# A change to a kernel

A Trainium2 kernel in Tile. Each change is traced through the code before it is run; then its result is given, and at the end why.

## The inputs

From the reference program:

~~~python
D_MODEL = 1024
BATCH = 1
SEQ = 256
DEPTH = 2
CTX_LEN = 256
GRID_W = 64
NORM_EPS = 1e-6
GDN_HEADS = 8
GDN_HEAD_DIM = 128
GDN_WIDTH = GDN_HEADS * GDN_HEAD_DIM
GDN_CHUNK = 64
QKV_CONV = 5
CMLP_GROUPS = 4
CMLP_CHUNK = 128
CMLP_WIDTH = 512
CMLP_GROUP_DIM = CMLP_WIDTH // CMLP_GROUPS
POOL_WINDOWS = (2, 4, 8, 16)
POOL_GROUPS = 4
POOL_WIDTH = 512
POOL_GROUP_DIM = POOL_WIDTH // POOL_GROUPS
N_BRANCH = 3
IN_SIZES = (GDN_WIDTH, GDN_WIDTH, GDN_WIDTH, GDN_WIDTH, 2 * GDN_HEADS, 2 * GDN_HEADS,
            CMLP_WIDTH, CMLP_WIDTH, POOL_WIDTH, N_BRANCH * D_MODEL)
IN_COLS = sum(IN_SIZES)
N_EXPERTS = 16
EXPERT_FF = 1024
EC_CAPACITY = 2
kernel_name = 'hybrid_gdn_cmlp_pool_ecmoe_dit'
~~~

The reference program's inputs, by name, type and shape:

~~~text
x: float32 [1, 256, 1024]
c: float32 [1, 1024]
ctx: float32 [1, 256, 1024]
c_ctx: float32 [1024]
w_ada: float32 [2, 1024, 6144]
b_ada: float32 [2, 6144]
norm1_w: float32 [2, 1024]
norm2_w: float32 [2, 1024]
w_in: float32 [2, 1024, 8736]
qkv_conv_w: float32 [2, 5, 3072]
gdn_a_log: float32 [2, 2, 8]
gdn_dt_bias: float32 [2, 2, 8]
gdn_norm_w: float32 [2, 128]
cmlp_ln_w: float32 [2, 512]
cmlp_ln_b: float32 [2, 512]
cmlp_w_s: float32 [2, 4, 128, 128]
cmlp_b_s: float32 [2, 4, 128]
pool_w: float32 [2, 4, 128, 128]
pool_scale: float32 [2, 512]
w_br_a: float32 [2, 1024, 1024]
w_br_b: float32 [2, 512, 1024]
w_br_c: float32 [2, 512, 1024]
w_out: float32 [2, 1024, 1024]
w_router: float32 [2, 1024, 16]
w_gate: float32 [2, 16, 1024, 1024]
w_up: float32 [2, 16, 1024, 1024]
w_down: float32 [2, 16, 1024, 1024]
final_norm_w: float32 [1024]
~~~

## The kernel

This version passes the check below. Parts that the changes do not touch are left out, as marked.

~~~python
import numpy as np
import concourse.bass as bass
from concourse import mybir
F32 = mybir.dt.float32
F32R = mybir.dt.float32r
U32 = mybir.dt.uint32
I32 = mybir.dt.int32
AF = mybir.ActivationFunctionType
ALU = mybir.AluOpType
AX = mybir.AxisListType
PSUM = bass.MemoryType.PSUM
DRAM = bass.MemoryType.DRAM
D = 1024
EPS = 1e-6
NH = 8
WINDOWS = (2, 4, 8, 16)
NE = 16
CAP = 32
BIG = 1e30
COL_Q, COL_K, COL_V, COL_Z = 0, 1024, 2048, 3072
COL_AB = 4096
COL_U, COL_VG, COL_P = 4128, 4640, 5152
COL_G = 5664
LEVELS = (1, 2, 4, 8, 16)
C_ID, C_ONE, C_CUM, C_NB, C_NM, C_IC, C_PX, C_IOTA, C_PCOL = 0, 128, 256, 512, 768, 1088, 1120, 1632, 1888
C_LEN = 1890
# ... lines 27 to 51 left out
        same = (r // (2 * b)) == (q // (2 * b))
# ... lines 53 to 62 left out
def _col_tiles(w):
    l, k, c = w.shape
    t = w.reshape(l, k // 512, 4, 128, c // 256, 256).transpose(0, 4, 1, 3, 2, 5)
    return np.ascontiguousarray(t).reshape(l, c // 256, k // 512, 128, 1024)
def _in_tiles(w):
    l = w.shape[0]
    ab = w[:, :, COL_AB:COL_AB + 32].reshape(l, 8, 128, 32).transpose(0, 2, 1, 3)
    return _col_tiles(np.concatenate([w[:, :, :COL_AB], w[:, :, COL_AB + 32:]], axis=2)), np.ascontiguousarray(ab)
def _ada_tiles(w):
    l = w.shape[0]
    t = w.reshape(l, 8, 128, 3, 2, 1024).transpose(0, 3, 4, 1, 2, 5)
    first = w[:, :, 0:2048].reshape(l, 8, 128, 2, 2, 512).transpose(0, 4, 1, 2, 3, 5).reshape(l, 2, 8, 128, 1024)
    return np.ascontiguousarray(np.concatenate([first[:, None], t[:, 1:]], axis=1))
def _expert_tiles(w):
    l, e = w.shape[:2]
    return np.ascontiguousarray(w.reshape(l, e, 4, 2, 128, D).transpose(0, 1, 2, 4, 3, 5)).reshape(l, e, 4, 128, 2 * D)
# ... lines 79 to 108 left out
PAGE = 2048
PAGES = 25
UNIT = 32
class Tl:
    def __init__(s, prog, shape, dt, space, name, lim):
        s.prog, s.shape, s.dt, s.space, s.name, s.lim = prog, list(shape), dt, space, name, lim
        n = 1
        for d in shape[1:]:
            n *= d
        s.n = n
        s.size = -(-n // UNIT) * UNIT
        s.addr, s.alive, s.left, s.first, s.last = None, False, 0, None, None
        s.writes, s.reads, s.pe = [], [], None
# ... lines 122 to 137 left out
class Page:
    def __init__(s, i, dt, cls=None):
        s.i, s.dt, s.cls, s.tile = i, dt, cls, None
    def real(s, prog):
        if s.tile is None:
            s.tile = prog.pool.tile([128, PAGE], s.dt, tag=f"page{s.i}", bufs=1, name=f"page{s.i}")
        return s.tile
class View:
    def __init__(s, tile, chain=()):
        s.tile, s.chain = tile, chain
    def __getitem__(s, i):
        return View(s.tile, s.chain + ((0, i),))
    def rearrange(s, pat, /, **kw):
        return View(s.tile, s.chain + ((1, pat, kw),))
    def bitcast(s, dt):
        return View(s.tile, s.chain + ((2, dt),))
    def to_broadcast(s, sh):
        return View(s.tile, s.chain + ((3, sh),))
    def rows(s, off, dims):
        return View(s.tile, s.chain + ((4, off, dims),))
    def ap(s, addr):
# ... lines 159 to 171 left out
    def real(s):
        return s.ap(s.tile.addr)
# ... lines 174 to 176 left out
    def __init__(s, prog, eng):
        s.prog, s.eng = prog, eng
    def __getattr__(s, fn):
        return lambda *a, **k: s.prog.record(s.eng, fn, a, k)
# ... lines 181 to 197 left out
class Prog:
    def __init__(s, nc, pool, banks, limits):
        s.nc, s.pool, s.banks = nc, pool, banks
        s.probe = Page(0, F32).real(s)
        s.ops, s.bias, s.gate, s.win, s.limits = [], 0, 0, limits["window"], limits
        s.tensor, s.vector, s.scalar, s.gpsimd = (Eng(s, (e,)) for e in ("pe", "dve", "act", "pool"))
        s.sync = Eng(s, ("dma",))
        s.ad = Eng(s, ("act", "dve"))
        s.av = Eng(s, ("act", "dve"))
    def tile(s, shape, dt=F32, name="", lim=None):
        return View(Tl(s, shape, dt, "sbuf", name, lim))
    def bank(s, name="", lim="ps"):
        return View(Tl(s, [128, 512], F32, "psum", name, lim))
    def dram(s, ap, name=""):
        t = Tl(s, list(ap.shape), F32, "dram", name, None)
        t.addr = ap
        return View(t)
# ... lines 215 to 218 left out
        op.succ, op.tiles, op.deps = [], {}, set()
# ... lines 220 to 269 left out
        def free(ap):
            n = 1
            for d in tuple(ap.shape)[1:]:
                n *= d
            return n
        def views():
            for v in list(op.a) + list(op.k.values()):
                if not isinstance(v, View) and hasattr(v, "shape") and hasattr(v, "ap"):
                    yield v
# ... lines 279 to 307 left out
    def order(s):
# ... lines 309 to 311 left out
        N = len(ops)
# ... lines 313 to 321 left out
        use = lambda t: ([("ps", 1)] if t.space == "psum" else [("sb", t.size)]) + (
            [(t.lim, 1)] if t.lim in s.limits else [])
        tiles = []
# ... lines 325 to 404 left out
        def release(t):
            t.alive = False
            for r, z in use(t):
                prof[r][front[0]:t.last + 1] -= z
            give(t, t.addr)
# ... lines 410 to 421 left out
        same = {"pe": 0.0, "act": 155.0, "dve": 130.0, "pool": 105.0, "dma": 1000.0}
# ... lines 423 to 427 left out
        def backlog(o, x):
            return sum(ops[y[1]].cost[o] for y in ready[o] if y < x and len(ops[y[1]].eng) == 1 and not started[y[1]])
# ... lines 430 to 539 left out
    def emit(s, out):
        eng = {"pe": s.nc.tensor, "act": s.nc.scalar, "dve": s.nc.vector, "pool": s.nc.gpsimd, "dma": s.nc.sync}
        r = lambda v: v.real() if isinstance(v, View) else v
        for op in out:
            a, k, fn = [r(v) for v in op.a], {n: r(v) for n, v in op.k.items()}, op.fn
            if fn == "copy":
                fn = "tensor_copy"
                if op.on == "act":
                    a, fn = a + [AF.Copy], "activation"
            if fn == "scale":
                if op.on == "act":
                    fn, a, k = "activation", a[:2] + [AF.Copy], dict(scale=a[2])
                else:
                    fn, a, k = "tensor_scalar", a + [None], dict(op0=ALU.mult)
            if fn == "affine":
                if op.on == "act":
                    fn, a, k = "activation", a[:2] + [AF.Identity], dict(scale=a[2], bias=a[3])
                else:
                    fn, k = "tensor_scalar", dict(op0=ALU.mult, op1=ALU.add)
            op.inst = getattr(eng[op.on], fn)(*a, **k)
ROOMY = 8
CREDIT, REFILL, START = 320.0, 256 / 3700.0, 250.0
XAT = (3, 7)
CALLS = (-3, -1)
EAT = 8
EARLY = 2
FIRST = -600
SPLIT = (0, 0)
LAST = (1, 0)
GATE = 3
LATE = 300
ORDER = ((), (0,1), (2,3), ())
FILL = (1,)
TURNS = ("bsbspbsbsbpbpbpb", "sspssp")
ROOM = dict(w=0, wa=0)
EVERY = (0.7, 1.0)
NY = 1
WIN = (2000, 1200, 5000)
class Mix:
    def __init__(s, l, k, full):
        s.l, s.k, s.full = l, k, full
        s.off, s.qoff = 256 * k, 256 * k if l == 0 else 0
        s.ya = [None] * 4
class Net:
    def __init__(s, tc, t, out, dbg=None):
        s.tc, s.t, s.out = tc, t, out
    def act(s, out, in_, func, **kw):
        s.nc.scalar.activation(out, in_, func, **kw)
    def tt(s, out, a, b, op, eng=None):
        (eng or s.nc.vector).tensor_tensor(out, a, b, op=op)
    def mm(s, out, lhsT, rhs, start, stop, chk=True):
        s.nc.tensor.matmul(out, lhsT, rhs, start=start, stop=stop, skip_group_check=not chk)
    def bc_rows(s, ap, off, dims):
        if isinstance(ap, View):
            return ap.rows(off, dims)
        return bass.AP(tensor=ap.tensor, offset=ap.offset + off, ap=[[0, 128]] + dims)
    def mod_rows(s, l, k, c):
        return s.modd[l][c // 2].rows((64 * (c % 2) + k) * 512, [[32 * 512, 2], [1, 512]])
    def bank(s, name):
        return s.p.bank(name)
    def rsqrt(s, out, x, shape):
        V = s.nc.vector
        y = s.p.tile([128] + shape, F32, name="rq")
        p = s.p.tile([128] + shape, F32, name="rq")
        V.tensor_scalar(out.bitcast(I32), x.bitcast(I32), -0.5, float(0x5f3759df), op0=ALU.mult, op1=ALU.add)
        for _ in range(2):
            s.tt(y, out, out, ALU.mult)
            s.tt(y, y, x, ALU.mult)
            V.tensor_scalar(p, y, 0.375, -1.25, op0=ALU.mult, op1=ALU.add)
            s.tt(p, p, y, ALU.mult)
            V.scalar_tensor_tensor(out, p, 1.875, out, op0=ALU.add, op1=ALU.mult)
    def rms_scale(s, out, ss):
        v = s.p.tile([128, 2], F32, name="rm")
        s.nc.vector.tensor_scalar(v, ss, 1.0 / D, EPS, op0=ALU.mult, op1=ALU.add)
        s.rsqrt(out, v, [2])
    def run(s):
        tc, t = s.tc, s.t
        limits = dict(w=3, hi=4, wa=4, wi=16, we=18, fill=0.94, window=800, spare=0, clock=4096 / 1.2, share=0.5, room=ROOM)
        with tc.tile_pool(name="sb", bufs=1) as sb, tc.tile_pool(name="ps", bufs=1, space=PSUM) as ps, \
                tc.tile_pool(name="dram", bufs=1, space=DRAM) as dp, tc.manual_schedule():
            banks = [ps.tile([128, 512], F32, name=f"bank{i}") for i in range(8)]
            s.p = s.nc = Prog(tc.nc, sb, banks, limits)
            s.modd = [[s.p.dram(dp.tile([128, 512], F32, name=f"mod{l}{g}")) for g in range(3)] for l in range(2)]
            s.rowsd = [[s.p.dram(dp.tile([48, 256], F32, name=f"rows{l}{k}")) for k in range(2)] for l in range(2)]
            s.record()
            s.p.emit(s.p.order())
    def record(s):
        nc, t, p = s.nc, s.t, s.p
        craw = p.tile([128, 8, 2], F32, name="craw")
        nc.sync.dma_start(craw, t["cs"])
        s.cst = p.tile([128, C_LEN], F32, name="cst")
        nc.sync.dma_start(s.cst[:, 0:C_CUM], t["cst"][:, 0:C_CUM])
        c = s.cst
        s.ident = c[:, C_ID:C_ID + 128]
# ... lines 634 to 639 left out
        s.iota = c[:, C_IOTA:C_IOTA + 256]
        s.pcol = c[:, C_PCOL:C_PCOL + 2]
        s.cs32 = p.tile([128, 8, 32], F32, name="cs32")
        nc.vector.memset(s.cs32, 0.0)
        cth = p.tile([128, 8, 2], F32, name="cth")
        s.act(cth, craw, AF.Tanh, scale=0.5)
        nc.vector.tensor_scalar(cth, cth, 0.5, 0.5, op0=ALU.mult, op1=ALU.add)
        s.tt(s.cs32[:, :, 0:2], cth, craw, ALU.mult)
        s.sel4 = p.tile([4, 4, 32], F32, name="sel4")
        nc.vector.tensor_copy(s.sel4, s.ident[0:4, 0:4, None].to_broadcast([4, 4, 32]))
        s.xs = [None, None]
        s.rows = [t["ctx"], t["x"]]
        s.xin = [p.tile([128, 2, D], F32, name="xin") for _ in range(2)]
        s.small = {}
        for n, sh in (("n1", [128, 2, 8]), ("conv", [128, 2, 24, 5]), ("psc", [128, 2, 4]), ("wr", [128, 2, 8, 16]),
                      ("alog", [128, 2, 16]), ("dtb", [128, 2, 16]), ("gnw", [128, 2])):
            s.small[n] = p.tile(sh, F32, name="sm_" + n)
        nc.sync.dma_start(s.small["n1"], t["n1"])
        s.A1 = p.tile([128, 2, 2, 8], F32, name="A1")
        s.B1 = p.tile([128, 2, 2, 8], F32, name="B1")
        s.later, s.calls, s.halves, s.shT, s.shw = [], 0, 0, {}, {}
        s.selA = p.tile([128, 2, 2], F32, name="selA")
        i4 = s.ident.rearrange("p (h a r) -> p h a r", h=2, a=2)
        s.tt(s.selA, i4[:, 0, :, 0:2], i4[:, 1, :, 0:2], ALU.add)
        for n, _ in enumerate(s.ada_in(0)):
            if n == EAT:
                s.mark = len(p.ops)
            if n in XAT:
                k = XAT.index(n)
                nc.sync.dma_start(s.xin[k], s.rows[k].rearrange("(t p) d -> p t d", p=128))
        p.bias = LATE
        nc.sync.dma_start(s.cst[:, C_CUM:C_LEN], t["cst"][:, C_CUM:C_LEN])
        for n in ("conv", "psc", "wr", "gnw"):
            nc.sync.dma_start(s.small[n], t[n])
        for n, w in (("alog", 16), ("dtb", 16)):
            nc.sync.dma_start(s.small[n], s.bc_rows(t[n], 0, [[w, 2], [1, w]]))
        p.bias = 0
        s.wr = p.tile([128, 2, 8, 32], F32, name="wr32")
        nc.gpsimd.memset(s.wr, 0.0)
        nc.vector.tensor_copy(s.wr[:, :, :, 0:16], s.small["wr"])
        nc.vector.tensor_scalar(s.small["gnw"], s.small["gnw"], 0.5, None, op0=ALU.mult)
        for l in range(2):
            s.layer(l)
    def pump(s, every):
        s.calls += every
        while s.later and s.calls >= 1:
            s.calls -= 1
            win, s.p.win = s.p.win, 10 ** 9
            if next(s.later[0], None) is None:
                s.later.pop(0)
            s.p.win = win
    def flush(s):
        while s.later:
            s.pump(1)
    def layer(s, l):
# ... lines 695 to 697 left out
        ms = (c, x)
        p.win = WIN[0]
        s.hh = [p.tile([128, 2, 512], F32R, name="hh") for _ in range(4)]
        s.hl = [p.tile([128, 2, 512], F32R, name="hl") for _ in range(4)]
        if l == 0:
            hs = [s.norm_T(m, *s.norm(m)) for m in ms]
        else:
            ns = [s.norm(m) for m in ms]
            hs = [s.norm_T(m, *a) for m, a in zip(ms, ns)]
        for m, h32 in zip(ms, hs):
            s.start(m, h32)
        s.later.append(s.ada(l, ((1, (0, 1)), (2, (0,) if LAST[l] else (0, 1)))))
        if l == 0:
            s.later.append(s.ada_in(1))
        s.every, s.calls = EVERY[l], CALLS[l]
        s.gdn(l, ms, s.side(l, ms))
        s.flush()
        r = s.moe_start(l, (0, 1) if l == 0 else (1,))
# ... lines 716 to 727 left out
    def ada(s, l, parts):
        nc, t = s.nc, s.t
        for g, halves in parts:
            ps = s.bank("ada")
            js = [j for a in halves for j in (2 * a, 2 * a + 1)]
            for k2 in range(4):
                ws = {}
                for kt in (2 * k2, 2 * k2 + 1):
                    for a in halves:
                        w = s.p.tile([128, 2, 512], F32, name="wada", lim="wa")
                        nc.sync.dma_start(w.rearrange("p a b -> p (a b)"), t["w_ada"][l, g, a, kt])
                        ws[kt, a] = w
                if k2 == 0:
                    b = s.p.tile([4, 512], F32, name="bada")
                    nc.sync.dma_start(b, t["b_ada"][l, g * 2048:g * 2048 + 2048].rearrange("(j c) -> j c", j=4))
                    for j in js:
                        s.mm(ps[32 * j:32 * j + 32, :], s.sel4[:, j, :], b, True, False)
                for kt in (2 * k2, 2 * k2 + 1):
                    for j in js:
                        s.mm(ps[32 * j:32 * j + 32, :], s.cs32[:, kt, :], ws[kt, j // 2][:, j % 2, :], False, kt == 7)
                yield 1
                yield 1
            mr = s.p.tile([128, 512], F32, name="mr")
            r = slice(32 * js[0], 32 * js[-1] + 32)
            s.p.av.copy(mr[r, :], ps[r, :])
            nc.sync.dma_start(s.modd[l][g][r, :], mr[r, :])
            if g == 1:
                s.shift(l, mr)
    def shift(s, l, mr):
# ... lines 757 to 761 left out
        s.shT[l] = s.p.tile([128, 2, 8], F32, name="shT")
# ... lines 763 to 768 left out
        part = s.p.tile([128, 2], F32, name="shp")
# ... lines 770 to 773 left out
        s.shw[l] = s.p.tile([128, 2, 16], F32, name="shw")
        nc.vector.tensor_copy(s.shw[l], out[:, 0:64].rearrange("p (r e) -> p r e", r=2)[:, :, 0:16])
    def ada_in(s, l):
        nc, t = s.nc, s.t
        for hf in range(2):
            ps = s.bank("ada")
            for kt in range(8):
                w = s.p.tile([128, 2, 512], F32, name="wada", lim="wi" if l == 0 else "wa")
                nc.sync.dma_start(w.rearrange("p a b -> p (a b)"), t["w_ada"][l, 0, hf, kt])
                if kt == 0:
                    b = s.p.tile([2, 512], F32, name="bada")
# ... lines 785 to 791 left out
            mr = s.p.tile([128, 512], F32, name="mr")
# ... lines 793 to 802 left out
    def wsplit(s, src):
# ... lines 804 to 808 left out
        w = s.p.tile([128, 4, 256], F32, name="w", lim="w")
        nc.sync.dma_start(w.rearrange("p k c -> p (k c)"), src)
        hl = s.p.tile([128, 2, 4, 256], F32R, name="hl", lim="hi")
# ... lines 812 to 817 left out
        s.p.bias = 0
        return hi, lo
    def block(s, x, kt):
        return x[kt] if len(x[0].tile.shape) == 2 else x[kt // 2][:, kt % 2, :]
    def proj(s, src, rng, xh=None, xl=None):
# ... lines 823 to 833 left out
        for u in range(n // 256):
            ps = s.bank("pj")
            v, bl = (ps[:, None, :], (u,)) if n == 512 else (ps.rearrange("p (b c) -> p b c", b=2), (0, 1))
            ops = [(b, 4 * kh + k, k, a, wt, xt) for kh, a in order for b in bl for k in range(4)
                   for wt, xt in ((w[kh][0], xh), (w[kh][0], xl), (w[kh][1], xh))]
            for z, (b, kt, k, a, wt, xt) in enumerate(ops):
                s.mm(v[:, b - bl[0], a[0]:a[1]], wt[:, k, 128 * b:128 * b + 128],
                     s.block(xt, kt)[:, rng.start + a[0]:rng.start + a[1]], z == 0, z == len(ops) - 1, chk=False)
            units.append((v, slice(bl[0], bl[-1] + 1)))
        return units
    def proj_tok(s, src, offs, xh=None, xl=None):
# ... lines 845 to 848 left out
        for o in offs:
            v = s.bank("pj").rearrange("p (b c) -> p b c", b=2)
            ops = [(i, 4 * kh + k, k, wt, xt) for kh, (hi, lo) in enumerate(w) for i in range(2) for k in range(4)
                   for wt, xt in ((hi, xh), (hi, xl), (lo, xh))]
            for z, (i, kt, k, wt, xt) in enumerate(ops):
                s.mm(v[:, i, :], xt[kt // 2][:, kt % 2, o + 128 * i:o + 128 * i + 128], wt[:, k, :], z == 0,
                     z == len(ops) - 1, chk=False)
            out.append(v)
        return out
    def start(s, m, h32):
        m.cl = s.p.tile([128, 2, 8, 16], F32, name="cl")
        s.decays(m.l, m.k, h32, m.cl)
    def gdn(s, l, ms, side):
        p = s.p
        Y, X = [], []
        for r in range(NY):
            Y.append(p.tile([128, 2, 8, 128], F32, name="Y"))
            s.nc.gpsimd.memset(Y[r], 0.0)
            X.append(p.tile([128, 2, 8, 32], F32, name="X64"))
            s.nc.gpsimd.memset(X[r], 0.0)
        full = [m for m in ms if m.full]
        qkv, zs = {}, {}
        def keys():
            for j in range(4):
                qkv[j] = {}
                yield from s.heads_in(l, j, ms, qkv[j])
                for z in ORDER[j]:
                    zs[z] = s.heads_z(l, z, full)
                    yield 1
        import itertools
        work = itertools.chain(keys(), side)
        take = lambda n: [next(work, None) for _ in range(n)]
        take(3)
        sol = {}
        for _ in s.heads_solve(ms, 0, qkv[0], Y[0], X[0], sol):
            take(FILL[0])
        for j in range(4):
            p.win = WIN[1]
            o, now, sol = {}, sol, {}
            while j < 3 and len(qkv.get(j + 1, ())) < len(ms):
                take(1)
            scan = s.scans(ms, j, qkv[j], now, o)
            solve = s.heads_solve(ms, j + 1, qkv[j + 1], Y[(j + 1) % NY], X[(j + 1) % NY], sol) if j < 3 else iter(())
            for c in TURNS[j > 2]:
                if c == "p":
                    take(1)
                else:
                    next(scan if c == "s" else solve, None)
            for g in (scan, solve):
                for _ in g:
                    pass
            while j not in zs:
                take(1)
            for i, m in enumerate(full):
                s.heads_out(m, j, o[m.k], qkv[j][m.k][4], zs[j][i])
        p.win = WIN[2]
        for _ in work:
            pass
    def norm(s, m):
        nc, l, k = s.nc, m.l, m.k
        x = s.xin[k] if l == 0 else s.p.tile([128, 2, D], F32, name="xin")
        ss = s.p.tile([128, 2], F32, name="ss")
        xr = x if l == 0 else s.xs[k]
        h32 = s.p.tile([128, 8, 256], F32, name="h32")
        n = 1 if l == 0 else 2
        part = ss[:, :, None] if n == 1 else s.p.tile([128, 2, n], F32, name="ssh")
        w = D // n
        for i in range(2):
            for h in range(n):
                s.act(h32.rearrange("p a b -> p (a b)")[:, 1024 * i + w * h:1024 * i + w * h + w], xr[:, i, w * h:w * h + w],
                      AF.Square, accum_out=part[:, i, h:h + 1])
        if n > 1:
            nc.vector.reduce_sum(ss, part, axis=AX.X)
        rs = s.p.tile([128, 2], F32, name="rstd")
        s.rms_scale(rs, ss)
        return x, xr, h32, rs
    def norm_T(s, m, x, xr, h32, rs):
        nc, l, k = s.nc, m.l, m.k
        for i in range(2):
            s.p.ad.scale(x[:, i, :], xr[:, i, :], rs[:, i:i + 1])
        ts = slice(m.off, m.off + 256)
        for kk in range(4):
            ps = s.bank("hT").rearrange("p (a b) -> p a b", a=2)
            for a in range(2):
                for i in range(2):
                    kt = 2 * kk + a
                    nc.tensor.transpose(ps[:, a, 128 * i:128 * i + 128], x[:, i, 128 * kt:128 * kt + 128], s.ident)
            for a in range(2):
                kt = 2 * kk + a
                s.p.ad.affine(h32[:, kt, :], ps[:, a, :], s.A1[:, l, k, kt:kt + 1], s.B1[:, l, k, kt:kt + 1])
            s.p.av.copy(s.hh[kk][:, :, ts], h32[:, 2 * kk:2 * kk + 2, :])
            s.tt(s.hl[kk][:, :, ts], h32[:, 2 * kk:2 * kk + 2, :], s.hh[kk].bitcast(F32)[:, :, ts], ALU.subtract,
                 nc.vector)
        return h32
    def decays(s, l, k, h32, cl):
        nc = s.nc
        V = nc.vector
        w = s.p.tile([128, 8, 32], F32, name="wab")
# ... lines 947 to 949 left out
        T = lambda n: s.p.tile([128, 2, 16], F32, name=n)
# ... lines 951 to 977 left out
        ea = s.p.tile([128, 16], F32, name="ea")
        s.act(ea, s.small["alog"][:, l, :], AF.Exp)
        V.tensor_scalar(ea, ea, -1.0, None, op0=ALU.mult)
        g = s.p.tile([128, 2, 16], F32, name="g")
# ... lines 982 to 1000 left out
        rw = s.p.tile([128, 256], F32, name="rw")
        V.tensor_copy(rw[0:48, :], tp[0:48, 0:256])
        nc.sync.dma_start(s.rowsd[l][k], rw[0:48, :])
    def cols32(s, name, ws, xs):
        ps = s.bank(name + "g")
        for r in range(2):
            for g in range(4):
                s.mm(ps[32 * g:32 * g + 32, 0:256], ws[4 * r + g], xs[4 * r + g], r == 0, r == 1)
        part = s.p.tile([128, 256], F32, name=name + "p")
        s.p.av.copy(part, ps[:, 0:256])
        out = s.bank(name)
        for i in range(2):
            s.mm(out[:, 32 * i:32 * i + 32], part[:, 128 * i:128 * i + 128], s.identc, True, True)
        return out
    def conv_silu(s, l, units, blk, out):
        cw = s.small["conv"]
        eng = s.nc.vector
        for v, bs in units:
            nb, n = (bs.stop - bs.start, out.tile.shape[2])
            raw = s.p.tile([128, nb, n], F32, name="raw")
            s.act(raw, v, AF.Copy)
            for b in range(nb):
                st = lambda a: a.rearrange("p (s t) -> p s t", t=256)
                acc, c, x = s.p.tile([128, n], F32, name="acc"), cw[:, l, blk + bs.start + b, :], st(raw[:, b, :])
# ... lines 1025 to 1033 left out
    def to_tokens(s, src, off, name):
        ps = s.bank(name).rearrange("p (t h c) -> p t h c", t=2, h=2)
        for i in range(2):
            for h in range(2):
                s.nc.tensor.transpose(ps[:, i, h, :], src[:, h, off + 128 * i:off + 128 * i + 128], s.ident)
        return ps
    def norms(s, src, n):
        S = n // 256
        q2 = s.p.tile([128, 2, n], F32, name="q2")
# ... lines 1043 to 1049 left out
        part = s.p.tile([128, 128 * S], F32, name="ssp")
# ... lines 1051 to 1054 left out
        out = s.p.tile([128, S, 2, 2], F32, name="ssq")
# ... lines 1056 to 1058 left out
    def win(s, l, first, block):
        return s.t["w_in"][l, (first - 32 * (first > COL_AB)) // 256 + block]
    def heads_in(s, l, j, ms, out):
# ... lines 1062 to 1064 left out
        kf = s.p.tile([128, 2, 512], F32, name="kf")
# ... lines 1066 to 1068 left out
        vf = s.p.tile([128, 2, 512], F32, name="vf")
        s.conv_silu(l, s.proj(col(COL_V), al), 16 + 2 * j, vf)
        vts = []
        for m in ms:
            vts.append(s.p.tile([128, 2, 2, 128], F32, name="vt"))
            s.act(vts[-1], s.to_tokens(vf, m.off, "vp"), AF.Copy)
        yield 1
        qT = s.p.tile([128, 2, qs.stop - qs.start], F32, name="qT")
        s.conv_silu(l, s.proj(col(COL_Q), qs), 2 * j, qT)
        sq = s.norms(qT, qs.stop - qs.start)
# ... lines 1079 to 1081 left out
    def keys(s, m, kf):
        nc = s.nc
        kp = s.to_tokens(kf, m.off, "kp")
        ss = s.p.tile([128, 2, 2], F32, name="ssk")
        for i in range(2):
            for h in range(2):
                sq = s.p.tile([128, 128], F32, name="sq")
                s.act(sq, kp[:, i, h, :], AF.Square, accum_out=ss[:, i, h:h + 1])
        rk = s.p.tile([128, 2, 2], F32, name="rk")
        nc.vector.tensor_scalar(ss, ss, 4.0 * EPS, None, op0=ALU.add)
        s.rsqrt(rk, ss, [2, 2])
        kt = s.p.tile([128, 2, 2, 128], F32, name="kt")
        for i in range(2):
            for h in range(2):
                s.p.ad.scale(kt[:, i, h, :], kp[:, i, h, :], rk[:, i, h:h + 1])
        kps = s.bank("kTp").rearrange("p (h c) -> p h c", h=2)
        for i in range(2):
            for h in range(2):
                nc.tensor.transpose(kps[:, h, 128 * i:128 * i + 128], kt[:, i, h, :], s.ident)
        kT = s.p.tile([128, 2, 256], F32, name="kT")
        s.act(kT, kps, AF.Copy)
        return kt, kT
    def scans(s, ms, j, qkv, sol, o):
        S = None
        for m in ms:
            box = []
            for _ in s.heads_scan(m, j, qkv[m.k], sol[m.k], S, box):
                yield 1
            o[m.k], S = box
    def heads_solve(s, ms, j, qkv, Y, XF, out):
        MT = [s.p.tile([128, 8, 128], F32, name="MT") for d in range(2)]
        part = {}
        for z, m in enumerate(ms):
            part[m.k] = s.products(m, j, qkv[m.k], [a[:, 4 * z:4 * z + 4, :] for a in MT])
            yield 1
        yield from s.inverse(MT, Y, XF)
        out.update({m.k: (Y[:, :, 4 * z:4 * z + 4, :],) + part[m.k] for z, m in enumerate(ms)})
    def products(s, m, j, qkv, MT):
        nc, l, k, full, cl = s.nc, m.l, m.k, m.full, m.cl
        B4 = [128, 2, 2, 128]
        kt, kT, vt, qT, _ = qkv
        col = s.col(cl, j)
        attn = qt = None
        if full:
            attn = s.p.tile([128, 2, 2, 2, 128], F32, name="attn")
            qt = s.p.tile([128, 2, 2, 2, 128], F32, name="qt")
        for i in range(2):
            ts = slice(128 * i, 128 * i + 128)
            E, Eb = s.p.tile(B4, F32, name="E"), s.p.tile(B4, F32, name="Eb")
# ... lines 1131 to 1149 left out
        return attn, qt
    def col(s, cl, j):
        return lambda i, kind: cl[:, i, kind, 4 * j:4 * j + 4].rearrange("p (d h) -> p d h", d=2)
    def heads_scan(s, m, j, qkv, sol, S, out):
        nc, k, full, cl = s.nc, m.k, m.full, m.cl
        V = nc.vector
        B4 = [128, 2, 2, 128]
        kt, kT, vt, _, _ = qkv
# ... lines 1158 to 1160 left out
        if full:
            o = s.p.tile(B4, F32, name="o")
        for n in range(2):
            vb = s.p.tile(B4, F32, name="vb")
            kd = s.p.tile(B4, F32, name="kd")
# ... lines 1166 to 1186 left out
            vn = s.p.tile(B4, F32, name="vn")
# ... lines 1188 to 1207 left out
            S2 = s.p.tile(B4, F32, name="S")
# ... lines 1209 to 1217 left out
            S = S2
            yield 1
        out += [o, S]
    def heads_z(s, l, j, ms):
        B4 = [128, 2, 2, 128]
        out = []
        for zv in s.proj_tok(s.win(l, COL_Z, j), [m.off for m in ms]):
            zv = zv.rearrange("p t (h c) -> p t h c", h=2)
            zs = s.p.tile(B4, F32, name="zs")
            s.act(zs, zv, AF.Tanh, scale=0.5)
            s.nc.vector.scalar_tensor_tensor(zs, zs, 1.0, zv, op0=ALU.add, op1=ALU.mult)
            out.append(zs)
        return out
    def heads_out(s, m, j, o, sq4, zs):
        nc = s.nc
        V = nc.vector
        B4 = [128, 2, 2, 128]
        so = s.p.tile([128, 2, 2], F32, name="so")
        for i in range(2):
            for h in range(2):
                s.act(s.p.tile([128, 128], F32, name="osq"), o[:, i, h, :], AF.Square, accum_out=so[:, i, h:h + 1])
        V.scalar_tensor_tensor(so, so, 1.0 / 128, sq4, op0=ALU.mult, op1=ALU.add)
        ro = s.p.tile([128, 2, 2], F32, name="ro")
# ... lines 1241 to 1244 left out
        yp = s.bank("yp").rearrange("p (h c) -> p h c", h=2)
# ... lines 1246 to 1248 left out
        m.ya[j] = s.p.tile([128, 2, 256], F32, name="ya")
        s.act(m.ya[j], yp, AF.Copy, scale=s.small["gnw"][:, m.l:m.l + 1])
    def inverse(s, MT, Y, XF):
        nc = s.nc
        V = nc.vector
        C4 = [128, 2, 8, 32]
        Q = [slice(32 * q, 32 * q + 32) for q in range(4)]
        flat = lambda a: a.rearrange("p d u c -> p (d u c)")
        units = [(d, u) for d in range(2) for u in range(8)]
        def c4(name):
            return s.bank(name).rearrange("p (d u c) -> p d u c", d=2, u=8)
        YT = s.p.tile(C4, F32, name="Yc")
# ... lines 1261 to 1266 left out
        X = s.p.tile(C4, F32, name="Xc")
        V.transpose(flat(X), flat(YT))
        for lv in range(1, 5):
# ... lines 1270 to 1273 left out
            Pn = s.p.tile(C4, F32, name="Pn")
# ... lines 1275 to 1279 left out
            X2 = s.p.tile(C4, F32, name="Xc")
            s.tt(flat(X2), flat(X), flat(qq), ALU.add)
            X = X2
            YT = s.p.tile(C4, F32, name="Yc")
# ... lines 1284 to 1295 left out
        Pn = s.p.tile([128, 8, 32], F32, name="P32")
# ... lines 1297 to 1302 left out
        yc = s.p.tile([128, 8, 32], F32, name="Y32")
# ... lines 1304 to 1311 left out
        H = (slice(0, 64), slice(64, 128))
# ... lines 1313 to 1316 left out
        Pn = s.p.tile([128, 8, 64], F32, name="P64")
# ... lines 1318 to 1325 left out
    def chunk_mlp(s, l, ms, rng, yb):
        nc, t = s.nc, s.t
        V = nc.vector
        lnw = s.p.tile([128, 512], F32, name="lnw")
        nc.sync.dma_start(lnw, s.bc_rows(t["lnw"], 512 * l, [[1, 512]]))
        lnb = s.p.tile([128, 512], F32, name="lnb")
        nc.sync.dma_start(lnb, s.bc_rows(t["lnb"], 512 * l, [[1, 512]]))
        wsb = s.p.tile([128, 4, 128], F32, name="wsb")
        nc.sync.dma_start(wsb, t["ws"][:, l])
        bsb = s.p.tile([128, 512], F32, name="bsb")
        nc.sync.dma_start(bsb, s.bc_rows(t["bs"], 512 * l, [[1, 512]]))
        vgs = [s.p.tile([128, 2, 512], F32, name="vg") for m in ms]
# ... lines 1338 to 1341 left out
        for vg in vgs:
            mv = s.p.tile([128, 2, 2], F32, name="mv")
            for i in range(2):
                bn = s.p.tile([128, 6], F32, name="bn")
                V.bn_stats(bn, vg[:, i, :])
                V.bn_aggr(mv[:, i, :], bn)
            rs = s.p.tile([128, 2], F32, name="lnr")
            ve = s.p.tile([128, 2], F32, name="ve")
# ... lines 1350 to 1355 left out
        for c in range(2):
            ug = s.p.tile([128, 2, rng.stop - rng.start], F32, name="ug")
# ... lines 1358 to 1360 left out
            for z, vg in enumerate(vgs):
# ... lines 1362 to 1366 left out
                mx = s.p.tile([128, 2, 2, 128], F32, name="mx")
# ... lines 1368 to 1371 left out
    def pooling(s, l, ms, yc):
        nc, t = s.nc, s.t
        pwb = s.p.tile([128, 4, 128], F32, name="pwb")
        nc.sync.dma_start(pwb, t["pw"][:, l])
        pts = [s.p.tile([128, 2, 512], F32, name="pt") for m in ms]
# ... lines 1377 to 1380 left out
        for z, (m, p) in enumerate(zip(ms, pts)):
            for c in range(2):
                if m.k == 0:
                    pm = s.p.tile([128, 2, 2, 256], F32, name="pm")
# ... lines 1385 to 1395 left out
                pl = s.p.tile([128, 2, 256], F32, name="pl")
# ... lines 1397 to 1402 left out
    def split_x(s, src, name):
        hi, lo = [], []
        if src[0].tile.n > 512:
            src = [x[:, b, :] for x in src for b in range(2)]
        for x in src:
            sh = [128, 512] if x.tile.n > 512 else list(x.tile.shape)
            hi.append(s.p.tile(sh, F32R, name=name + "h"))
            lo.append(s.p.tile(sh, F32R, name=name + "l"))
            s.p.av.copy(hi[-1], x)
            s.tt(lo[-1], x, hi[-1].bitcast(F32), ALU.subtract)
        return hi, lo
    def side(s, l, ms):
        t, V = s.t, s.nc.vector
        ms = [m for m in ms if m.full]
# ... lines 1417 to 1420 left out
        new = lambda name: s.p.tile([128, 2, n], F32, name=name)
# ... lines 1422 to 1448 left out
    def merge(s, m):
        l, k, nc, t = m.l, m.k, s.nc, s.t
        V = nc.vector
        if s.xs[k] is None:
            s.xs[k] = s.p.tile([128, 2, D], F32, name="xs")
            nc.sync.dma_start(s.xs[k], s.rows[k].rearrange("(t p) d -> p t d", p=128))
        x = s.xs[k]
        row = lambda name, ap: (lambda r: (nc.sync.dma_start(r, ap), r)[1])(s.p.tile([128, D], F32, name=name))
# ... lines 1457 to 1460 left out
        m.h = s.p.tile([128, 2, D], F32, name="h2")
        m.ss = s.p.tile([128, 2, 4], F32, name="ss2")
# ... lines 1463 to 1465 left out
        for c in range(4):
# ... lines 1467 to 1469 left out
            y = s.p.tile([128, 2, 256], F32, name="mgs")
# ... lines 1471 to 1473 left out
        for c in range(4):
# ... lines 1475 to 1478 left out
            tm = s.p.tile([128, 2, 256], F32, name="tm")
            s.tt(tm, v, g1[:, None, cs].to_broadcast([128, 2, 256]), ALU.mult)
            s.tt(x[:, :, cs], x[:, :, cs], tm, ALU.add)
            sq = s.p.tile([128, 2, 256], F32, name="sq2")
# ... lines 1483 to 1485 left out
            if c == 2:
                s.act(s.p.tile([128, 1], F32, name="warm"), m.ss[:, 0, 0:1], AF.Exp, scale=0.0)
            hT = s.p.tile([128, 2, 256], F32, name="h2T")
# ... lines 1489 to 1495 left out
    def route(s, m, XT, so):
        nc, t, l, k, h = s.nc, s.t, m.l, m.k, m.h
        V, G = nc.vector, nc.gpsimd
        if True:
            ss = s.p.tile([128, 2], F32, name="ss3")
            V.reduce_sum(ss, m.ss, axis=AX.X)
            rs = s.p.tile([128, 2], F32, name="rs2")
            s.rms_scale(rs, ss)
            lp = s.cols32("lg", [s.wr[:, l, kt, :] for kt in range(8)], [m.hT[kt // 2][:, kt % 2, :] for kt in range(8)])
            lg = s.p.tile([128, 2, 16], F32, name="lgs")
            for i in range(2):
                V.scalar_tensor_tensor(lg[:, i, :], lp[:, 32 * i:32 * i + 16], rs[:, i:i + 1], s.shw[l][:, k, :], op0=ALU.mult, op1=ALU.add)
            hh = [s.p.tile([128, D], F32R, name="h2h") for _ in range(2)]
            hl = [s.p.tile([128, D], F32R, name="h2l") for _ in range(2)]
            mx = s.p.tile([128, 2], F32, name="mx")
            V.reduce_max(mx, lg, axis=AX.X)
            V.tensor_scalar(mx, mx, -1.0, None, op0=ALU.mult)
            af = s.p.tile([128, 2, 16], F32, name="af")
            sm = s.p.tile([128, 2], F32, name="sm")
# ... lines 1515 to 1521 left out
            aT = s.p.tile([16, 2, 256], F32, name="aT")
            V.tensor_copy(aT[:, 0, :], tp[0:16, 0:256])
            tw = s.p.tile([16, CAP], F32, name="tw")
            ti = s.p.tile([16, CAP], U32, name="ti")
# ... lines 1526 to 1532 left out
            tf = s.p.tile([16, CAP], F32, name="tf")
            V.tensor_copy(tf, ti)
            for i in range(2):
                for z in range(2):
                    e = slice(512 * z, 512 * z + 512)
                    s.act(h[:, i, e], h[:, i, e], AF.Copy, scale=rs[:, i:i + 1])
                    s.act(hh[i][:, e], h[:, i, e], AF.Copy)
                    s.tt(hl[i][:, e], h[:, i, e], hh[i][:, e].bitcast(F32), ALU.subtract, G)
            bd = s.p.tile([16, NE, CAP], F32R, name="bd")
            s.tt(bd, tf[:, None, :].to_broadcast([16, NE, CAP]),
                 s.ident[0:16, 0:16, None].to_broadcast([16, NE, CAP]), ALU.mult)
            onesr = s.p.tile([16, 128], F32R, name="onesr")
            s.p.win = 60
# ... lines 1546 to 1549 left out
            P = s.p.tile([128, 2, NE * CAP], F32R, name="P")
            for i in range(2):
                V.tensor_scalar(P[:, i, :], ip, s.pcol[:, i:i + 1], None, op0=ALU.is_equal)
            cp = s.bank("colT")
            for q in range(4):
                r = slice(32 * q, 32 * q + 32)
                s.mm(cp[r, 0:4], tf, s.ident[0:16, q:16:4], True, True)
                s.mm(cp[r, 4:8], tw, s.ident[0:16, q:16:4], True, True)
            ct = s.p.tile([128, 8], F32, name="ct")
            s.act(ct, cp[:, 0:8], AF.Copy)
            PT = s.p.tile([128, 4, 256], F32, name=f"PT{k}")
            for g in range(4):
                G.tensor_scalar(PT[:, g, :], s.iota, ct[:, g:g + 1], ct[:, 4 + g:5 + g], op0=ALU.is_equal, op1=ALU.mult)
            for kt in range(8):
                xp = s.bank("xg")
                ks = slice(128 * kt, 128 * kt + 128)
                for i in range(2):
                    s.mm(xp, hh[i][:, ks], P[:, i, :], i == 0, False)
                    s.mm(xp, hl[i][:, ks], P[:, i, :], False, i == 1)
                xv = xp.rearrange("p (e c) -> p e c", e=NE)
                sh = s.shT[l][:, k, kt:kt + 1]
                if kt % 2:
                    s.act(XT[kt][:, :, so:so + CAP], xv, AF.Identity, bias=sh)
                else:
                    V.tensor_scalar(XT[kt][:, :, so:so + CAP], xv, sh, None, op0=ALU.add)
        return PT
    def moe_start(s, l, streams):
        n = len(streams)
        XT = [s.p.tile([128, NE, CAP * n], F32, name="XT") for _ in range(8)]
        return dict(l=l, streams=streams, XT=XT, PT=[], g2=[])
    def moe_route(s, r, m):
        l, k = m.l, m.k
        r["PT"].append(s.route(m, r["XT"], CAP * len(r["PT"])))
    def moe(s, r):
        nc, t = s.nc, s.t
        l, streams, XT, PT, g2 = r["l"], r["streams"], r["XT"], r["PT"], r["g2"]
        n = len(streams)
        ns = CAP * n
        xs = [s.xs[k] for k in streams]
        last = l == 1
        for k in streams:
            g = s.p.tile([128, D], F32, name=f"g2{k}")
            s.nc.sync.dma_start(g, s.mod_rows(l, k, 5))
            g2.append(g)
        for e in range(NE):
            s.expert(l, e, n, ns, XT, g2)
            if e % 4 == 3:
                for z, k in enumerate(streams):
                    for i in range(2):
                        for dh in range(2):
                            ds = slice(512 * dh, 512 * dh + 512)
                            cb = s.bank("cmb")
                            s.mm(cb, PT[z][:, e // 4, 128 * i:128 * i + 128], s.yst[z][:, ds], True, True)
                            s.tt(xs[z][:, i, ds], xs[z][:, i, ds], cb, ALU.add)
        if last:
            s.final(xs[0])
    def final(s, x):
        nc = s.nc
        fw = s.p.tile([128, D], F32, name="fw")
        nc.sync.dma_start(fw, s.bc_rows(s.t["fnw"], 0, [[1, D]]))
        o = s.p.tile([128, 2, D], F32, name="fo")
        sq = s.p.tile([128, 2, D], F32, name="sq2")
        ss = s.p.tile([128, 2, 2], F32, name="ssf")
        for i in range(2):
            for h in range(2):
                cs = slice(512 * h, 512 * h + 512)
                s.act(sq[:, i, cs], x[:, i, cs], AF.Square, accum_out=ss[:, i, h:h + 1])
                s.tt(o[:, i, cs], x[:, i, cs], fw[:, cs], ALU.mult, nc.gpsimd)
        s2 = s.p.tile([128, 2], F32, name="ssf")
        nc.vector.reduce_sum(s2, ss, axis=AX.X)
        rs = s.p.tile([128, 2], F32, name="rsf")
        s.rms_scale(rs, s2)
        for i in range(2):
            s.p.ad.scale(o[:, i, :], o[:, i, :], rs[:, i:i + 1])
            nc.sync.dma_start(s.out[128 * i:128 * i + 128, :], o[:, i, :])
    def wexp(s, src):
        w = s.p.tile([128, 2, D], F32, name="we", lim="we")
        s.nc.sync.dma_start(w.rearrange("p k c -> p (k c)"), src)
        return w
    def expert(s, l, e, n, ns, XT, g2):
        nc, t = s.nc, s.t
        V = nc.vector
        if e % 4 == 0:
            s.yst = [s.p.tile([128, D], F32, name="yst") for z in range(n)]
        wg, wu, wd = t["w_gate"][l, e], t["w_up"][l, e], t["w_down"][l, e]
        hid = s.p.tile([128, 512], F32, name="hid")
        sg = s.p.tile([128, 512], F32, name="sg")
        if n == 2:
            ga, up = s.bank("ga"), s.bank("up")
        else:
            ga = up = s.bank("gu")
        for kk in range(4):
            a = s.wexp(wg[kk])
            b = s.wexp(wu[kk])
            s.p.bias = FIRST if e == 0 else 0
            for q in range(2):
                kt = 2 * kk + q
                for z, (w, ps) in enumerate(((a, ga), (b, up))):
                    for hf in range(2):
                        r = 64 * hf if n == 2 else 64 * z + 32 * hf
                        s.mm(ps[r:r + ns, :], XT[kt][:, e, :], w[:, q, 512 * hf:512 * hf + 512], kt == 0, kt == 7)
            s.p.bias = 0
        r = slice(0, 128) if n == 2 else slice(64, 128)
        s.act(sg[r], ga[0:r.stop - r.start], AF.Silu)
        s.tt(hid[r], sg[r], up[r], ALU.mult)
        m = r.stop - r.start
        tp = s.bank("hT")[:, 0:4 * m].rearrange("p (c m) -> p c m", c=4)
        for c in range(4):
            nc.tensor.transpose(tp[:, c, :], hid[r, 128 * c:128 * c + 128], s.ident[r, r])
        hT = s.p.tile([128, 4, 2, ns], F32, name="hT")
        V.tensor_copy(hT.rearrange("p c h s -> p c (h s)"), tp)
        yp = s.bank("yp")
        nq = 2 if n == 2 else 4
        w = D // nq
        for kk in range(4):
            a = s.wexp(wd[kk])
            for q in range(2):
                ft = 2 * kk + q
                for dq in range(nq):
                    s.mm(yp[ns * dq:ns * dq + ns, 0:w], hT[:, ft % 4, ft // 4, :], a[:, q, w * dq:w * dq + w],
                         ft == 0, ft == 7)
        ro = 32 * (e % 4)
        for z in range(n):
            for dq in range(nq):
                r, cs = slice(ns * dq + 32 * z, ns * dq + 32 * z + 32), slice(w * dq, w * dq + w)
                s.tt(s.yst[z][ro:ro + 32, cs], yp[r, 0:w], g2[z][r, cs], ALU.mult)
def build(tc, t, out):
    Net(tc, t, out).run()
def kernel(**inputs):
    import concourse.bacc as _bacc
    import concourse.tile as _tile
    from concourse.bass_utils import run_bass_kernel_spmd as _run
    nc = _bacc.Bacc("TRN2", target_bir_lowering=False, num_devices=1)
    arrays, t = {}, {}
    for name, a in _layouts(inputs).items():
        arrays[f"in_{name}_dram"] = a
        t[name] = nc.dram_tensor(f"in_{name}_dram", a.shape, mybir.dt.from_np(a.dtype), kind="ExternalInput").ap()
    out = nc.dram_tensor("out_0_dram", (256, D), F32, kind="ExternalOutput").ap()
# ... lines 1688 to 1692 left out
~~~

## The check

Each version is built for the chip and then run in the instruction-level simulator with its race detector on. The run must end, and the outputs must be finite and agree with the reference within bounds. A version can fail by a data race, a semaphore race, a deadlock, NaN or inf, wrong values, a read of memory that it has not written, or a refusal by the build. The simulator fills memory that was never written with NaN and refuses most reads of bytes that still belong to an earlier tile. Tile gives a tile its slot at its first write; tiles of one tag take their slots in the order in which the code first writes them, while other ready work may be reordered; a deadlock over slots is found when the kernel is built.

## Change 1, to the kernel above

~~~diff
--- before.py
+++ after.py
@@ -567,6 +567,7 @@
 SPLIT = (0, 0)
 LAST = (1, 0)
 GATE = 3
+ORDERZ = ((0,), (0, 1))
 LATE = 300
 ORDER = ((), (0,1), (2,3), ())
 FILL = (1,)
@@ -1572,7 +1573,19 @@
                     s.act(XT[kt][:, :, so:so + CAP], xv, AF.Identity, bias=sh)
                 else:
                     V.tensor_scalar(XT[kt][:, :, so:so + CAP], xv, sh, None, op0=ALU.add)
-        return PT
+            PL = None
+            if l == 0:
+                return PT, PL
+            cl = s.bank("colL")
+            for q in range(4):
+                r = slice(32 * q, 32 * q + 32)
+                s.mm(cl[r, 0:1], tf, s.ident[0:16, NE - 1:NE], True, True)
+                s.mm(cl[r, 1:2], tw, s.ident[0:16, NE - 1:NE], True, True)
+            c2 = s.p.tile([128, 2], F32, name="ct2")
+            s.act(c2, cl[:, 0:2], AF.Copy)
+            PL = s.p.tile([128, 256], F32, name=f"PL{k}")
+            G.tensor_scalar(PL, s.iota, c2[:, 0:1], c2[:, 1:2], op0=ALU.is_equal, op1=ALU.mult)
+        return PT, PL
     def moe_start(s, l, streams):
         n = len(streams)
         XT = [s.p.tile([128, NE, CAP * n], F32, name="XT") for _ in range(8)]
@@ -1591,42 +1604,66 @@
             g = s.p.tile([128, D], F32, name=f"g2{k}")
             s.nc.sync.dma_start(g, s.mod_rows(l, k, 5))
             g2.append(g)
+        nq = 2 if n == 2 else 4
+        w = D // nq
+        g2l = None
+        if last:
+            g2l = s.p.tile([128, w], F32, name="g2l")
+            for dq in range(nq):
+                q = slice(ns * dq, ns * dq + ns)
+                s.act(g2l[q, :], g2[0][q, w * dq:w * dq + w], AF.Copy)
+        zs = ORDERZ[n - 1]
+        fin = None
         for e in range(NE):
-            s.expert(l, e, n, ns, XT, g2)
-            if e % 4 == 3:
-                for z, k in enumerate(streams):
+            if e == NE - 1 and last:
+                fin = [s.bank("fin").rearrange("p (i c) -> p i c", i=2) for _ in range(4)]
+                for dq in range(4):
+                    c4 = slice(256 * dq, 256 * dq + 256)
                     for i in range(2):
-                        for dh in range(2):
-                            ds = slice(512 * dh, 512 * dh + 512)
-                            cb = s.bank("cmb")
-                            s.mm(cb, PT[z][:, e // 4, 128 * i:128 * i + 128], s.yst[z][:, ds], True, True)
-                            s.tt(xs[z][:, i, ds], xs[z][:, i, ds], cb, ALU.add)
+                        s.mm(fin[dq][:, i, :], s.ident, xs[0][:, i, c4], i == 0, False, chk=False)
+                    for i in range(2):
+                        s.mm(fin[dq][:, i, :], PT[0][0][0:96, 3, 128 * i:128 * i + 128], s.yst[0][0:96, c4], False, False, chk=False)
+            yl = s.expert(l, e, n, ns, XT, g2, g2l)
+            if e % 4 == 3 and not (last and e == NE - 1):
+                s.combine(xs, PT, zs, e // 4, 128)
         if last:
-            s.final(xs[0])
-    def final(s, x):
+            for i in range(2):
+                for dq in range(4):
+                    r = slice(32 * dq, 32 * dq + 32)
+                    s.mm(fin[dq][:, i, :], PT[0][1][r, 128 * i:128 * i + 128], yl[r, :], False, i == 1, chk=False)
+            s.final(fin)
+    def combine(s, xs, PT, zs, g, rows):
+        for z in zs:
+            for i in range(2):
+                for dh in range(2):
+                    d = slice(512 * dh, 512 * dh + 512)
+                    cb = s.bank("cmb")
+                    s.mm(cb, PT[z][0][0:rows, g, 128 * i:128 * i + 128], s.yst[z][0:rows, d], True, True)
+                    s.tt(xs[z][:, i, d], xs[z][:, i, d], cb, ALU.add)
+    def final(s, fin):
         nc = s.nc
         fw = s.p.tile([128, D], F32, name="fw")
         nc.sync.dma_start(fw, s.bc_rows(s.t["fnw"], 0, [[1, D]]))
         o = s.p.tile([128, 2, D], F32, name="fo")
-        sq = s.p.tile([128, 2, D], F32, name="sq2")
-        ss = s.p.tile([128, 2, 2], F32, name="ssf")
-        for i in range(2):
-            for h in range(2):
-                cs = slice(512 * h, 512 * h + 512)
-                s.act(sq[:, i, cs], x[:, i, cs], AF.Square, accum_out=ss[:, i, h:h + 1])
-                s.tt(o[:, i, cs], x[:, i, cs], fw[:, cs], ALU.mult, nc.gpsimd)
+        ss = s.p.tile([128, 2, 4], F32, name="ssf")
+        for dq, x in enumerate(fin):
+            cs = slice(256 * dq, 256 * dq + 256)
+            for i in range(2):
+                s.act(s.p.tile([128, 256], F32, name="sqf"), x[:, i, :], AF.Square, accum_out=ss[:, i, dq:dq + 1])
+            s.tt(o[:, :, cs], x, fw[:, None, cs].to_broadcast([128, 2, 256]), ALU.mult)
         s2 = s.p.tile([128, 2], F32, name="ssf")
         nc.vector.reduce_sum(s2, ss, axis=AX.X)
         rs = s.p.tile([128, 2], F32, name="rsf")
         s.rms_scale(rs, s2)
+        nc.vector.tensor_scalar(o[:, 0, :], o[:, 0, :], rs[:, 0:1], None, op0=ALU.mult)
+        s.act(o[:, 1, :], o[:, 1, :], AF.Copy, scale=rs[:, 1:2])
         for i in range(2):
-            s.p.ad.scale(o[:, i, :], o[:, i, :], rs[:, i:i + 1])
             nc.sync.dma_start(s.out[128 * i:128 * i + 128, :], o[:, i, :])
     def wexp(s, src):
         w = s.p.tile([128, 2, D], F32, name="we", lim="we")
         s.nc.sync.dma_start(w.rearrange("p k c -> p (k c)"), src)
         return w
-    def expert(s, l, e, n, ns, XT, g2):
+    def expert(s, l, e, n, ns, XT, g2, g2l):
         nc, t = s.nc, s.t
         V = nc.vector
         if e % 4 == 0:
@@ -1668,6 +1705,10 @@
                 for dq in range(nq):
                     s.mm(yp[ns * dq:ns * dq + ns, 0:w], hT[:, ft % 4, ft // 4, :], a[:, q, w * dq:w * dq + w],
                          ft == 0, ft == 7)
+        if l == 1 and e == NE - 1:
+            yl = s.p.tile([128, w], F32, name="yl")
+            s.tt(yl, yp[:, 0:w], g2l, ALU.mult)
+            return yl
         ro = 32 * (e % 4)
         for z in range(n):
             for dq in range(nq):
~~~

### Trace

1. Hunks in order.
 - `ORDERZ = ((0,), (0, 1))` is a host constant.
 - `route` gains, for l = 1, a bank "colL", tiles "ct2" and "PL{k}", and returns a pair.
 - `moe` gains "g2l" [128, w] and four "fin" banks before expert 15 of the last layer. Expert 15's combine is replaced by matmuls into those banks.
 - `combine` holds the old combine loop.
 - `final` reads PSUM views instead of `x`. "sq2" is replaced by small "sqf" tiles, "ssf" becomes [128, 2, 4], and the two last scales get fixed engines.
 - `expert` takes `g2l` and returns "yl" [128, 256] for l = 1, e = 15.

2. Does every user of the pair unpack it? `moe_route` appends the pair to `r["PT"]`. `len(r["PT"])` still counts streams, so `so` is 0, then 32. Both printed users index it: `PT[z][0][0:rows, g, ...]` in `combine`, and `PT[0][0]`, `PT[0][1]` in `moe`. For l = 0 the second entry is None and only `if last` reads it. Part of `layer` is left out and is not guessed at.

3. Is "colL" right? `s.mm(cl[r, 0:1], tf, s.ident[0:16, NE - 1:NE], True, True)` has lhsT [16, 32] and rhs [16, 1], so the output [32, 1] is tf[15, :]. It is written for q = 0..3 at partitions 0, 32, 64 and 96. Column 1 gets tw[15, :] likewise. The second start clears the has_written bits of bank × quadrant but not the data, and each product is a single shot. All 128 rows of both columns are written before `s.act(c2, cl[:, 0:2], AF.Copy)`. GpSimd then reads only SBUF (`s.iota`, `c2`), as it must. PL[32q + c, t] = (t == token of slot c) · weight, four copies of expert 15's row block.

4. Does PT's row layout agree with the split? `s.ident[0:16, q:16:4]` picks experts q, q+4, q+8 and q+12, so group 3 has experts 12, 13 and 14 in rows 0..95 and 15 in 96..127. `PT[0][0][0:96, 3, ...]` thus excludes exactly expert 15, which PL supplies. Nothing is counted twice, because the old combine is skipped by `not (last and e == NE - 1)`.

5. g2l: the printed call is `s.moe_start(l, (0, 1) if l == 0 else (1,))`, so in the last layer n = 1, ns = 32, nq = 4, w = 256. The four copies cover partitions 0–31, 32–63, 64–95 and 96–127, with columns 0, 256, 512 and 768 onward. `mod_rows` broadcasts with partition step 0, so every row of g2 is the same and every g2l row block holds the gate columns of its dq. All bytes are written.

6. Expert 15: yp rows 32dq..32dq+31 hold the 32 slots' output for columns 256dq on, and dq = 0..3 fills 128 rows × 256. `s.tt(yl, yp[:, 0:w], g2l, ALU.mult)` has one PSUM input and one SBUF input. Was `w` overwritten by the gate/up loop's `(w, ps)`? `w = D // nq` comes after that loop and the down loop assigns only `a`, so it is 256. The return precedes the yst writes, and nobody reads yst rows 96..127 afterward.

7. yst before expert 15: it is allocated at e = 12, and experts 12, 13 and 14 write rows 0, 32 and 64 onward, each for four column ranges. The fin matmul reads rows 0:96 and is recorded before expert 15. All 96 rows × 256 columns are written, so no NaN enters through row 96 and up.

8. Accumulation in fin[dq], a bank of 2 × 256 fp32 = 512 columns, by hand for dq = 0. Ident i = 0 has start True: bits of all four quadrants are cleared and columns 0..255 written. Ident i = 1 has start False: its bits are clear, so it overwrites 256..511 with x. PT i = 0 and 1 then add, and PL i = 0 and 1 add. dq = 3 is the same with columns 768..1023. Stop has no effect on hardware by the Trainium skill's PSUM page, and the group check is skipped.

9. Could the recorder's reordering place ident i = 1 ahead of i = 0, so that the later start clears its bits? Their regions are disjoint. The ordering code in `record`/`order` is not printed. The printed `proj_tok` also writes i = 1 columns after a start only at z == 0, so the recorder must represent a bank-wide start, but the exact line cannot be quoted. This stays a residual risk.

10. Values: the PL matmul for dq has lhsT PL[32dq:32dq+32, tokens of i] and rhs yl[32dq:32dq+32, 256]. Both start at the same partition, with K = 32, M = 128, N = 256. The output is token × column of block dq, matching `cs` in `final`. Row starts 0/32/64/96 are allowed positions.

11. Row tiles sharing a bank: bank fin[dq] is written by K = 128, K = 96, then K = 32 at row 32dq. Do different row tiles of one tiling mode meet? The four PL row tiles go to four different banks, and the two writes in one bank use the same row tile. The K = 128 and K = 96 writes start at row 0. The collision that the Trainium skill's PSUM page measures is between row tiles of one mode. PL also waits for yl, made by VectorE after expert 15's matmuls, and the fin prefix is recorded before those. For fin[3], rows 0..95 against 96..127 would matter only if the prefix were moved next to PL and K = 96 ran as smaller tiles. The skill does not say how K = 96 is tiled. The risk is small.

12. Banks: four fin banks leave four. Expert 15 uses "gu", "hT" and "yp", three at most. If fin starts right after the combine of e = 11, experts 12..14 still have four. fin[2] and fin[3] need the dh = 1 combine, which needs one "cmb" bank out of the four that fin leaves. No cycle of banks forms from this.

13. x freshness: the fin ident matmul reads `xs[0][:, i, c4]` after the combine of e = 11 in record order. That is a read after write on one tile. No later write of xs exists in layer 1.

14. `final`: ACT reads x[:, i, :] from PSUM with Square and writes a sum to each ss[:, i, dq], 8 cells all filled before `reduce_sum`. VectorE multiplies the same bank by fw. Both engines read one bank, and the tile framework serialises any same-bank pair of two engines within a tensor. The fw broadcast [128, 2, 256] matches o[:, :, cs]. Scaling by rs is in place, same start and step. ACT Copy with a [128, 1] scale already appears in `route`. Every o element is written before the output DMA.

15. Space: g2l, PL and yl are 1 KiB each and sqf tiles are 1 KiB each, while the 8 KiB "sq2" of `final` goes. Net growth is small.

16. Weighing: no certain fault was found. The riskiest access is the late accumulation into four long-held fin banks. Its values close with `s.mm(fin[dq][:, i, :], s.ident, ..., i == 0, False, chk=False)` as the only start per bank. What is left is the unprinted ordering of matmuls within a bank and the row tile question. The forecast is that the version passes.

Verdict before the run: it passes the check (chance of passing: 83 in 100).

### Result

The version passed the check. It also gave the right result on a Trainium2 chip.

## Why change 1 passed

A near version failed with a data race:

~~~text
PsumBankConflict: PSUM bank conflict (core 0): PE WRITE(bank4_69) and the earlier PE WRITE(bank4_69) both use PSUM bank 4, partitions 0-31, and nothing orders them: the earlier instruction is PE instruction #13580 and engine PE is only synchronized with PE instructions through #13579. PSUM collision: two Tensor Engine matmuls from different row tiles (stationary operands at SBUF partitions 0 and 32, tiling mode 32x128) write the same PSUM bank quadrant (partitions 0-127 and 0-127) without ordering. The PE array runs different row tiles of one tiling mode concurrently; on trn2 this is NRT error 1004 (PSUM_COLLISION) at 4 or more fp32 columns per matmul and silently wrong sums at 1-2 columns.
[cut]
~~~

From that version to this one (the hunks that bear on the fault; 4 others are left out):

~~~diff
--- before.py
+++ after.py
@@ -1616,26 +1614,25 @@
                 s.act(g2l[q, :], g2[0][q, w * dq:w * dq + w], AF.Copy)
         zs = ORDERZ[n - 1]
-        parts = [(i, dh) for i in range(2) for dh in range(2)]
-        ds = lambda dh: slice(512 * dh, 512 * dh + 512)
         fin = None
         for e in range(NE):
             if e == NE - 1 and last:
-                fin = {}
-                for i, dh in parts:
-                    cb = fin[i, dh] = s.bank("fin")
-                    s.mm(cb, s.ident, xs[0][:, i, ds(dh)], True, False, chk=False)
-                    s.mm(cb, PT[0][0][0:96, 3, 128 * i:128 * i + 128], s.yst[0][0:96, ds(dh)], False, False, chk=False)
+                fin = [s.bank("fin").rearrange("p (i c) -> p i c", i=2) for _ in range(4)]
+                for dq in range(4):
+                    c4 = slice(256 * dq, 256 * dq + 256)
+                    for i in range(2):
+                        s.mm(fin[dq][:, i, :], s.ident, xs[0][:, i, c4], i == 0, False, chk=False)
+                    for i in range(2):
+                        s.mm(fin[dq][:, i, :], PT[0][0][0:96, 3, 128 * i:128 * i + 128], s.yst[0][0:96, c4], False, False, chk=False)
             yl = s.expert(l, e, n, ns, XT, g2, g2l)
             if e % 4 == 3 and not (last and e == NE - 1):
                 s.combine(xs, PT, zs, e // 4, 128)
         if last:
-            for i, dh in parts:
-                for h in range(2):
-                    r = slice(64 * dh + 32 * h, 64 * dh + 32 * h + 32)
-                    s.mm(fin[i, dh][:, 256 * h:256 * h + 256], PT[0][1][r, 128 * i:128 * i + 128], yl[r, :], False, True, chk=False)
+            for i in range(2):
+                for dq in range(4):
+                    r = slice(32 * dq, 32 * dq + 32)
+                    s.mm(fin[dq][:, i, :], PT[0][1][r, 128 * i:128 * i + 128], yl[r, :], False, i == 1, chk=False)
             s.final(fin)
     def combine(s, xs, PT, zs, g, rows):
         for z in zs:
-            s.p.bias = 60 * (z == 0 and len(zs) == 2 and g == 3)
             for i in range(2):
                 for dh in range(2):
@@ -1650,9 +1646,10 @@
         nc.sync.dma_start(fw, s.bc_rows(s.t["fnw"], 0, [[1, D]]))
         o = s.p.tile([128, 2, D], F32, name="fo")
-        ss = s.p.tile([128, 2, 2], F32, name="ssf")
-        for (i, h), x in fin.items():
-            cs = slice(512 * h, 512 * h + 512)
-            s.act(s.p.tile([128, 512], F32, name="sqf"), x, AF.Square, accum_out=ss[:, i, h:h + 1])
-            s.tt(o[:, i, cs], x, fw[:, cs], ALU.mult)
+        ss = s.p.tile([128, 2, 4], F32, name="ssf")
+        for dq, x in enumerate(fin):
+            cs = slice(256 * dq, 256 * dq + 256)
+            for i in range(2):
+                s.act(s.p.tile([128, 256], F32, name="sqf"), x[:, i, :], AF.Square, accum_out=ss[:, i, dq:dq + 1])
+            s.tt(o[:, :, cs], x, fw[:, None, cs].to_broadcast([128, 2, 256]), ALU.mult)
         s2 = s.p.tile([128, 2], F32, name="ssf")
         nc.vector.reduce_sum(s2, ss, axis=AX.X)
~~~

The most fragile place is the last accumulation into the "fin" banks. The short matmuls use 32 rows of `PL` and `yl`, so each is a row tile starting at 0, 32, 64 or 96. The line that keeps it sound is `s.mm(fin[dq][:, i, :], PT[0][1][r, 128 * i:128 * i + 128], yl[r, :], False, i == 1, chk=False)` with `r = slice(32 * dq, 32 * dq + 32)`. Of these short matmuls, bank `fin[dq]` receives only row tile 32·dq, twice, for i = 0 and 1; the other row tiles write other banks.

The near version split output columns inside a bank: `fin[i, dh][:, 256 * h:256 * h + 256]` with `r = slice(64 * dh + 32 * h, ...)`. For dh = 0 that gives rows 0 and 32 in one bank. The message names stationary partitions 0 and 32, mode 32x128, and PE instruction #13580 as the earlier of the two writes, with PE synchronized only through #13579, so nothing orders it before the later write. It names bank4_69, not the tile, so the pair is likely h = 0 and h = 1.

The rule is in the message and the Trainium skill's PSUM page: row tiles of one mode may not write one bank × quadrant unordered, and disjoint columns do not help. One start per bank, `i == 0` on the identity product, keeps the sums: the i = 1 half finds clear bits and overwrites.

The trace in hindsight. Step 11 decided it: "The four PL row tiles go to four different banks", which recounts correctly. Step 6 has one false phrase: "the down loop assigns only `a`". It also binds `kk`, `q`, `ft` and `dq`; none is `w`, so 256 stands. Steps 9 and 12 rest on unprinted ordering code, and step 14 on serialisation assumed under `tc.manual_schedule()`. The pass settles these for the schedule built, as it does step 11's doubt about K = 96 beside K = 32. The chip's right result shows no harm there; other schedules are not run.

To carry over. When short-K matmuls from several start partitions accumulate into shared PSUM banks, list the start row for each bank × quadrant: row tiles of one tiling mode must go to different banks or quadrants or be ordered, since disjoint columns do not separate them.
